# A change to a kernel

A Trainium2 kernel in raw Bass. Each change is traced through the code before it is run; then its result is given, and at the end why.

## The inputs

From the reference program:

~~~python
D_MODEL = 1024
BATCH = 1
SEQ = 1024
DEPTH = 1
MEM_LEN = 256
RWKV_HEAD_DIM = 64
RWKV_WIDTH = D_MODEL // 2
RWKV_HEADS = RWKV_WIDTH // RWKV_HEAD_DIM
DECAY_LORA = 64
ICLR_LORA = 64
GATE_LORA = 160
RWKV_IN = 3 * RWKV_WIDTH + DECAY_LORA + ICLR_LORA + GATE_LORA
RWKV_GN_EPS = 64e-5
DIFF_HEAD_DIM = 64
DIFF_WIDTH = D_MODEL - RWKV_WIDTH
DIFF_HEADS = DIFF_WIDTH // (2 * DIFF_HEAD_DIM)
DIFF_IN = 3 * DIFF_WIDTH
MIX_IN = RWKV_IN + DIFF_IN
Q_BLOCK = 128
CROSS_HEADS = 4
CROSS_HEAD_DIM = D_MODEL // CROSS_HEADS
N_EXPERTS = 32
TOP_K = 4
D_FF_EXPERT = D_MODEL
SWIGLU_LIMIT = 7.0
SWIGLU_ALPHA = 1.702
MOE_BLOCK = 128
NORM_EPS = 1e-5
kernel_name = 'hymba_rwkv7_diffattn_moe_layer'
_drawn_inputs = setup_inputs
def setup_inputs(seed: int = 0) -> dict:
    key = jax.random.key(seed)
    ks = iter(jax.random.split(key, 48))
    f32 = jnp.float32
    L, D, E, F = DEPTH, D_MODEL, N_EXPERTS, D_FF_EXPERT
    C, d = RWKV_WIDTH, DIFF_HEAD_DIM
    def normal(shape, scale):
        return scale * jax.random.normal(next(ks), shape, f32)
    def gain(shape):
        return 1.0 + 0.02 * jax.random.normal(next(ks), shape, f32)
    def uniform(shape, lo, hi):
        return jax.random.uniform(next(ks), shape, f32, lo, hi)
    return {
        'x': normal((BATCH, SEQ, D), 1.0),
        'mem': normal((BATCH, MEM_LEN, D), 1.0),
        'norm_mix_g': gain((L, D)),
        'w_in': normal((L, D, MIX_IN), D ** -0.5),
        'shift_mu': uniform((L, RWKV_IN), 0.0, 1.0),
        'w0': uniform((L, C), -4.0, 1.0),
        'w_decay_up': normal((L, DECAY_LORA, C), 0.5 * DECAY_LORA ** -0.5),
        'a0': normal((L, C), 0.1),
        'w_iclr_up': normal((L, ICLR_LORA, C), ICLR_LORA ** -0.5),
        'w_gate_up': normal((L, GATE_LORA, C), GATE_LORA ** -0.5),
        'k_k': 0.85 + normal((L, C), 0.02),
        'k_a': gain((L, C)),
        'r_k': normal((L, RWKV_HEADS, RWKV_HEAD_DIM), 0.1),
        'lnx_g': gain((L, C)),
        'lnx_b': normal((L, C), 0.01),
        'lambda_q1': normal((L, d), 0.1),
        'lambda_k1': normal((L, d), 0.1),
        'lambda_q2': normal((L, d), 0.1),
        'lambda_k2': normal((L, d), 0.1),
        'subln_g': gain((L, 2 * d)),
        'w_out': normal((L, D, D), D ** -0.5),
        'norm_cross_g': gain((L, D)),
        'norm_mem_g': gain((L, D)),
        'w_cq': normal((L, D, D), D ** -0.5),
        'w_ckv': normal((L, D, 2 * D), D ** -0.5),
        'w_co': normal((L, D, D), D ** -0.5),
        'norm_ffn_g': gain((L, D)),
        'w_router': normal((L, D, E), D ** -0.5),
        'b_router': normal((L, E), 0.01),
        'w1': normal((L, E, D, 2 * F), D ** -0.5),
        'b1': normal((L, E, 2 * F), 0.01),
        'w2': normal((L, E, F, D), F ** -0.5),
        'b2': normal((L, E, D), 0.01),
        'norm_final_g': gain((D,)),
    }
def setup_inputs(seed=0):
    import zlib
    import numpy as np
    out = dict(_drawn_inputs(seed))
    spreads = {}
    factors = {'k_k': 3.499,
     'lnx_b': 6.765,
     'norm_cross_g': 6.26,
     'norm_mem_g': 4.999,
     'b1': 44.927,
     'b2': 51.434,
     'norm_final_g': 8.076,
     'norm_ffn_g': 5.462,
     'b_router': 8.0}
    for name, (base, spread) in spreads.items():
        noise = np.random.default_rng([zlib.crc32(name.encode()), seed]).standard_normal(out[name].shape)
        drawn = base * np.exp(spread * noise) if base else spread * noise
        out[name] = __import__('jax').numpy.asarray(drawn.astype(out[name].dtype))
    for name, factor in factors.items():
        out[name] = (out[name] * factor).astype(out[name].dtype)
    return out
~~~

## The kernel

This version passes the check below. Parts that the changes do not touch are left out, as marked.

~~~python
from contextlib import ExitStack
import numpy as np
import concourse.bass as bass
from concourse import mybir
F32 = mybir.dt.float32
BF16 = mybir.dt.bfloat16
F32R = mybir.dt.float32r
I32 = mybir.dt.int32
U32 = mybir.dt.uint32
ALU = mybir.AluOpType
ACT = mybir.ActivationFunctionType
AX = mybir.AxisListType.X
P = 128
# ... lines 14 to 16 left out
    def __init__(self, sem, names, back=1):
        self.sem, self.names, self.start = sem, names, max(1, back * len(names))
        self.at = 0
    def round(self):
        self.at = 0
    def value(self, name, i=0):
        return i * len(self.names) + self.start + self.names.index(name) + 1
    def step(self, name):
        self.at %= len(self.names)
        assert self.names[self.at] == name, (self.names[self.at], name)
        self.at += 1
        return self.sem, 1
    def so_far(self, i=0):
        return i * len(self.names) + self.start + self.at
    def end(self, rounds=1):
        return rounds * len(self.names) + self.start
class Scope:
    spent = []
    def __init__(self, nc, ctx, name):
        self.nc, self.ctx, self.name = nc, ctx, name
    def sb(self, name, shape, dt=F32):
        return self.ctx.enter_context(self.nc.sbuf_tensor(f"{self.name}_{name}", shape, dt))
    def ps(self, name, shape, dt=F32):
        return self.ctx.enter_context(self.nc.psum_tensor(f"{self.name}_{name}", shape, dt))
    def sem(self, name):
        made = self.nc.alloc_semaphore(f"{self.name}_{name}")
        self.ctx.callback(Scope.spent.append, made)
        return made
    def steps(self, name, names, back=1):
        return Steps(self.sem(name), names, back)
# ... lines 47 to 51 left out
def scope(nc, ctx, name):
    return Scope(nc, ctx, name)
# ... lines 54 to 56 left out
    C.ident = S.sb("ident", [P, P])
    made = S.steps("pool_made", ["zero", "ident"])
    with nc.Block() as block:
        @block.gpsimd
        def _(pool):
            pool.sem_inc(made.sem, made.start)
            pool.memset(C.ident[:], 0.0).then_inc(*made.step("zero"))
            pool.wait_ge(made.sem, made.so_far())
            pool.affine_select(out=C.ident[:], in_=C.ident[:], compare_op=ALU.not_equal,
                               fill=1.0, base=0, pattern=[[-1, P]], channel_multiplier=1).then_inc(*made.step("ident"))
            pool.wait_ge(made.sem, made.end())
def project_channels(nc, name, w, rounds, per, high, low, result, scale=None, mu=None):
    T = 1024
    with ExitStack() as ctx:
        S = scope(nc, ctx, name)
# ... lines 72 to 99 left out
            def _(sp):
                def load(c, i, column):
                    sp.wait_ge(split_high.sem, split_high.value(*before(c, i)))
                    sp.wait_ge(split_low.sem, split_low.value(*before(c, i)))
                    sp.dma_start(raw[:, c % 2], w[:, ds(column, P)]
                                 .rearrange("(k p) n -> p k n", p=P)).then_inc(w_in[c % 2], 16)
                def loads(i):
                    for c in range(per):
                        load(c, i, i * (per * P) + c * P)
                each_round(sp, loads)
                if rounds > 1:
                    load(0, rounds, 0)
# ... lines 112 to 182 left out
    at = 0
    places = []
    for name, source, n in wanted:
        part = vectors[:, at:at + n]
        C.vector[name] = part
# ... lines 188 to 194 left out
    C.qk_scale = S.sb("qk_scale", [P, 2])
    C.cross_scale = S.sb("cross_scale", [P, 2])
    C.lam = S.sb("lam", [P, 1])
    C.lam_in = S.sb("lam_in", [P, 4 * 64])
# ... lines 199 to 201 left out
def front(nc, I, u, pieces, high, low, kv_rows, places, C):
    D, TT = 1024, 8
# ... lines 204 to 209 left out
        S = scope(nc, ctx, "front")
        gains = S.sb("gains", [P, D])
        mem_gains = S.sb("mem_gains", [P, D])
        rows = S.sb("rows", [P, 2, D])
# ... lines 214 to 217 left out
        sums, mean, root, rstd = (S.sb(n, [P, TT + 2]) for n in ("sums", "mean", "root", "rstd"))
# ... lines 219 to 228 left out
        pe_steps = S.steps("pe", ["mem0", "mem1"] + [n for m in range(8) for n in [f"kv{m}"] + [f"turn{t}" for t in turns_after.get(m, [])]] +
                           [f"value{t}" for t in range(TT)])
        act_steps = S.steps("act", ["mem_sum0", "mem_sum1", "mem_root", "mem0", "mem1"] + [f"sum{t}" for t in range(TT)] + ["root"] +
                            [n for m in range(8) for n in [f"kv{m}"] + ([f"split{m - 6}"] if m >= 6 else []) +
                             [f"high{t}" for t in turns_after.get(m, [])]] +
                            ["powers"] + [f"value{t}" for t in range(TT)])
        dve_steps = S.steps("dve", ["mem_mean", "mem_rstd", "mem_rows0", "mem_rows1", "mean", "rstd", "rows0", "rows1"] +
                            [n for t in range(TT) for n in ([f"split{t - 6}"] if t >= 6 else []) + [f"low{t}"] + ([f"rows{t + 2}"] if t + 2 < TT else [])] +
                            ["q_scale", "k_scale", "cross_scale", "product0", "product1", "sums", "difference", "lambda"])
# ... lines 238 to 393 left out
def diff_attention(nc, q, k, v, heads, oT, C):
    H, T, B = 4, 1024, 8
    HIDDEN = -1.0e30
    units = [(b, h) for b in range(B) for h in range(H)]
    N = len(units)
    RING = 3
    with ExitStack() as ctx:
        S = scope(nc, ctx, "attn")
        bias = S.sb("bias", [P, H, T])
# ... lines 403 to 405 left out
        high = S.sb("high", [P, 2, 2])
# ... lines 407 to 409 left out
        square = S.sb("square", [P, 2, P])
# ... lines 411 to 423 left out
        raised = S.steps("raised", ["exp0", "exp1"], back=2)
# ... lines 425 to 427 left out
        rooted = S.sem("rooted")
        scaled = S.steps("scaled", ["block"], back=1)
        crossed = S.steps("crossed", ["block"], back=2)
        stored = S.steps("stored", ["block"], back=2)
        with nc.Block() as block:
            @block.gpsimd
            def _(pool):
                pool.sem_inc(ready.sem, ready.start)
                pool.iota(dist[:], pattern=[[1, T]], base=P - T, channel_multiplier=-1,
                          allow_small_or_imprecise_dtypes=True).then_inc(*ready.step("dist"))
                pool.wait_ge(ready.sem, ready.so_far())
                pool.affine_select(out=dist[:], in_=dist[:], compare_op=ALU.is_ge, fill=HIDDEN * 256,
                                   base=T - P, pattern=[[-1, T]], channel_multiplier=1).then_inc(*ready.step("masked"))
                pool.wait_ge(ready.sem, ready.so_far())
# ... lines 442 to 445 left out
                dve.wait_ge(ready.sem, ready.value("masked"))
# ... lines 447 to 453 left out
                    dve.wait_ge(scored.sem, scored.value("unit", u))
# ... lines 455 to 457 left out
                            dve.wait_ge(turned.sem, turned.value("unit", u - RING))
# ... lines 459 to 503 left out
            def _(act):
# ... lines 505 to 507 left out
                def raise_(u):
# ... lines 509 to 512 left out
                    for c in range(2):
                        act.wait_ge(raised.sem, raised.so_far(u))
                        act.activation(score[:, par, c, 0:n], score[:, par, c, 0:n], ACT.Exp,
                                       bias=high[:, u % 2, c:c + 1],
                                       accum_out=total[:, u % 2, c:c + 1]).then_inc(*raised.step(f"exp{c}"))
                def copy_weights(u):
                    b, h = units[u]
                    n = (b + 1) * P
                    act.wait_ge(turned.sem, turned.value("unit", u))
                    act.wait_ge(valued.sem, valued.value("unit", u - 2))
                    act.copy(flipT[:, u % 2, 0:n], flipped[:, 0:n]).then_inc(*copied.step("weights"))
                def take_values(u):
                    b, h = units[u]
                    taken.round()
                    act.wait_ge(valued.sem, valued.value("unit", u))
                    act.activation(heads[:, b, h * P:(h + 1) * P], values[:, u % 2, 0:P], ACT.Copy,
                                   scale=weight[:, u % 4, 0:1]).then_inc(*taken.step("values"))
                    act.wait_ge(taken.sem, taken.so_far(u))
                    act.activation(square[:, u % 2, :], heads[:, b, h * P:(h + 1) * P], ACT.Square,
                                   accum_out=sums[:, u:u + 1]).then_inc(*taken.step("square"))
# ... lines 533 to 541 left out
                act.activation(mean, mean, ACT.Sqrt).then_inc(rooted, 1)
                for b in range(B):
                    act.wait_ge(crossed.sem, crossed.value("block", b))
                    if b == 0:
                        act.wait_ge(normed.sem, normed.value("gain"))
                    act.activation(oT[:, :, b * P:(b + 1) * P],
                                   flipped[:, (b % 2) * 512:(b % 2 + 1) * 512]
                                   .rearrange("p (h n) -> p h n", h=H),
                                   ACT.Copy, scale=gain[:, 0:1]).then_inc(*stored.step("block"))
                act.wait_ge(stored.sem, stored.end(B))
            @block.tensor
            def _(pe):
# ... lines 554 to 557 left out
                def score_unit(u):
# ... lines 559 to 561 left out
                    for c in range(2):
                        rows = slice(64 * c, 64 * c + 64)
                        for at in range(0, n, 512):
                            to = min(n, at + 512)
                            ins = pe.matmul(scores[:, c, at:to], q[rows, h, b * P:(b + 1) * P], k[rows, h, at:to],
                                            start=True, stop=True)
                    ins.then_inc(*scored.step("unit"))
                def turn_unit(u):
# ... lines 570 to 575 left out
                    ins.then_inc(*turned.step("unit"))
                def apply_unit(u):
# ... lines 578 to 583 left out
                    ins.then_inc(*valued.step("unit"))
                score_unit(0)
                for u in range(N + 2):
                    if u + 1 < N:
                        score_unit(u + 1)
                    if 1 <= u <= N:
                        turn_unit(u - 1)
                    if u >= 2:
                        apply_unit(u - 2)
                for b in range(B):
                    pe.wait_ge(scaled.sem, scaled.value("block", b))
                    pe.wait_ge(stored.sem, stored.value("block", b - 2))
                    for h in range(H):
# ... lines 597 to 762 stand in the diff
    NCH, H, CT = 8, 8, 4
    LEVELS = 7
    with ExitStack() as ctx:
        S = scope(nc, ctx, "chunk")
        early = S.sb("early", [P, 2, CT, P])
        centre, lag = early[:, 0], early[:, 1]
        power = S.sb("power", [P, 3, CT, P])
        ar = S.sb("ar", [P, CT, 2, P])
        kc = S.sb("kc", [P, CT, P])
        bc = S.sb("bc", [P, CT, P])
        vc = S.sb("vc", [P, CT, P])
# ... lines 774 to 777 left out
        corr = S.sb("corr", [P, H, 4, P])
        part = S.sb("part", [P, H, P])
        inv = S.sb("inv", [P, H, P])
        invT = S.sb("invT", [P, H, P])
        prod = corr[:, :, 2, :]
# ... lines 783 to 785 left out
        pairs = S.ps("pairs", [P, 2, 512])
        straight = S.ps("straight", [P, 2, 512])
        crossed = S.ps("crossed", [P, 2, 512])
        mixed = S.ps("mixed", [P, 2, 512])
        groups = range(2)
        level_names = [f"l{l}_{what}{g}" for l in range(1, LEVELS) for what in ("p", "q") for g in groups]
        pe_steps = S.steps("products", ["turn", "bonus"] + [f"corr{h}" for h in range(H)] +
                           ["l0_0", "l0_1", "rhs"] + level_names + ["solve", "state", "y"])
        act_steps = S.steps("act", ["v", "k", "b", "rhs"] +
                            [f"l{l}_p{g}" for l in range(1, LEVELS) for g in groups] + ["solve", "y"])
        pool_steps = S.steps("pool", ["v"] + [f"part{l}" for l in range(LEVELS)])
        dve_steps = S.steps("vector", ["r", "a", "edge", "state_in"] + [f"mask{h}" for h in range(H)] + ["bonus"] +
                            [f"l0_{w}{g}" for g in groups for w in ("t", "s")] +
                            [f"l{l}_{w}{g}" for l in range(1, LEVELS) for g in groups for w in ("s", "t")
                             if not (l == LEVELS - 1 and w == "s")] +
                            ["add0", "add1", "scale0", "scale1"])
# ... lines 802 to 804 left out
        wide = [P, CT, P]
# ... lines 806 to 811 left out
        def half(x, l, n):
            return x.rearrange("p h (b two m) -> p h b two m", two=2, m=2 ** l)[:, :, :, n, :]
        def level(x, g, l):
            return x[:, g, 0:256].rearrange("p (h b m) -> p h b m", h=4, m=2 ** l)
        with nc.Block() as block:
# ... lines 817 to 870 left out
            def _(dve):
# ... lines 872 to 888 left out
                        dve.tensor_tensor(bc[:], kk, av, ALU.mult).then_inc(*ahead_dve.step("b0"))
# ... lines 890 to 899 left out
                def chunk(i, more):
# ... lines 901 to 930 left out
                    for l in range(1, LEVELS):
                        for g in groups:
# ... lines 933 to 935 left out
                            if l < LEVELS - 1:
                                to = half(four(inv, g), l, 0)
                                dve.tensor_tensor(to, to, level(straight, g, l), ALU.add).then_inc(*dve_steps.step(f"l{l}_s{g}"))
                            to = half(four(invT, g), l, 1)
# ... lines 940 to 1046 left out
        S = scope(nc, ctx, "routs")
        rstd = S.sb("rstd", [P, 64])
        rows = S.sb("rows", [P, 2, 512])
        cols = S.sb("cols", [P, 2, 4, P])
        flipped = S.ps("flipped", [P, 2, 512])
        pair = ["even", "odd"]
        mean, variance = S.sb("mean", [P, 64]), S.sb("variance", [P, 64])
        stats = S.steps("stats", ["sum", "mean", "subtract", "squares", "var", "rstd"])
        made_squares, rooted = S.sem("made_squares"), S.sem("rooted")
# ... lines 1056 to 1066 left out
                dve.tensor_reduce(mean[:].rearrange("p (c g) -> p c g", c=4), y, AX, ALU.add).then_inc(*stats.step("sum"))
# ... lines 1068 to 1097 left out
            def _(act):
                act.sem_inc(gained.sem, gained.start)
                act.wait_ge(stats.sem, stats.value("subtract"))
                act.activation(squared, centred, ACT.Square).then_inc(made_squares, 1)
                act.wait_ge(stats.sem, stats.value("var"))
                act.activation(variance[:], variance[:], ACT.Sqrt).then_inc(rooted, 1)
                with act.Fori(0, 4) as i:
                    for j in range(2):
                        act.wait_ge(turned.sem, turned.value(pair[j], i))
                        act.wait_ge(gated.sem, gated.value(pair[j] + "_gate", i - 1))
                        for c in range(4):
                            act.activation(cols[:, j, c, :], flipped[:, j, c * P:(c + 1) * P], ACT.Identity,
                                           bias=C.vector["lnx_b"][:, c:c + 1],
                                           scale=C.vector["lnx_g"][:, c:c + 1]).then_inc(*gained.step(f"{pair[j]}{c}"))
            @block.tensor
            def _(pe):
                pe.sem_inc(turned.sem, turned.start)
                with pe.Fori(0, 4) as i:
                    for j in range(2):
                        pe.wait_ge(scaled.sem, scaled.value(pair[j], i))
                        pe.wait_ge(gained.sem, gained.value(f"{pair[j]}3", i - 1))
                        for c in range(4):
                            ins = pe.transpose(flipped[:, j, c * P:(c + 1) * P], rows[:, j, c * P:(c + 1) * P], C.ident[:])
                        ins.then_inc(*turned.step(pair[j]))
def project_and_norm(nc, name, lhs, w, x, gain, C, load, high, low):
    D, T, COLS, TT = 1024, 1024, 256, 8
# ... lines 1124 to 1126 left out
        S = scope(nc, ctx, name)
# ... lines 1128 to 1131 left out
        rows = S.sb("rows", [P, 2, D])
        junk = S.sb("junk", [P, D])
        sums, mean, root, rstd = (S.sb(n, [P, TT]) for n in ("sums", "mean", "root", "rstd"))
# ... lines 1135 to 1143 left out
        pe_steps = S.steps("pe", cells + [n for s in steps_of for n in ([cell(LAST, s)] if s < TT else []) +
                                          ([f"turn{s - 2}"] if 0 <= s - 2 < TT else [])])
        act_steps = S.steps("act", ["high0", "w0"] + [f"high{t}" for t in range(1, TT)] + [f"w{c}" for c in range(1, PARTS)] +
                            [n for s in steps_of for n in ([f"root{s - 1}"] if 0 <= s - 1 < TT else []) +
                             ([f"sum{s}"] if s < TT else []) + ([f"out{s - 2}"] if 0 <= s - 2 < TT else [])])
        dve_steps = S.steps("dve", ["low0", "w0"] + [f"low{t}" for t in range(1, TT)] + ["w1"] +
                            [n for c in range(LAST) for n in [cell(c, t) for t in range(TT)] + ([f"w{c + 2}"] if c + 2 < PARTS else [])] +
                            [n for s in steps_of for n in ([cell(LAST, s)] if s < TT else []) +
                             ([f"mean{s - 1}"] if 0 <= s - 1 < TT else []) +
                             ([f"rest{s - 3}"] if 0 <= s - 3 < TT else []) +
                             ([f"rstd{s - 1}", f"rows{s - 1}"] if 0 <= s - 1 < TT else [])])
        with nc.Block() as block:
            @block.sync
            def _(sp):
                def part(c):
                    if c >= 2:
                        sp.wait_ge(dve_steps.sem, dve_steps.value(f"w{c - 2}"))
                    sp.dma_start(raw[:, c % 2], w[:, c * COLS:(c + 1) * COLS].rearrange("(k p) n -> p k n", p=P)).then_inc(w_in[c % 2], 16)
                part(0)
                part(1)
                sp.dma_start(gains[:], row_to_all(gain)).then_inc(gain_in, 16)
                for t in range(TT):
                    sp.dma_start(x[:, t * D:(t + 1) * D], load[t * P:(t + 1) * P, :]).then_inc(x_in[t], 16)
                part(2)
                part(3)
# ... lines 1169 to 1291 left out
        def _(sp):
            sp.dma_start(kT.rearrange("p (a b) n -> p a (b n)", b=2), kv_rows[0:4].rearrange("a p n -> p a n")).then_inc(arrived, 16)
            sp.dma_start(v.rearrange("p a b n -> p a (b n)"), kv_rows[4:8].rearrange("a p n -> p a n")).then_inc(arrived, 16)
def cross_attention(nc, qT, kT, v, arrived, oT, C):
    H, M = 4, 256
    with ExitStack() as ctx:
        S = scope(nc, ctx, "cross")
        prob = S.sb("prob", [P, 2, H * M])
        probT = S.sb("probT", [P, 2 * H, P])
        high = S.sb("high", [P, 2, H])
# ... lines 1302 to 1309 left out
        raised = S.steps("raised", [f"exp{h}" for h in range(H)], back=2)
# ... lines 1311 to 1787 left out
def experts(nc, I, h_rows, row_token, y_rows, raw, loaded, R, C):
    D, UNITS = 1024, 8
    LIMIT, ALPHA = 7.0, 1.702
    N, GROUPS = WINDOW, SLOTS // 32
    with ExitStack() as ctx:
# ... lines 1793 to 1824 left out
        with nc.Block() as block:
# ... lines 1826 to 1960 left out
            def _(pe):
                pe.sem_inc(pe_steps.sem, pe_steps.start)
                def window(r, w):
                    pe_steps.round()
                    pe.wait_ge(dve_x.sem, dve_x.value("x", r))
                    for u in range(UNITS):
# ... lines 1967 to 1971 left out
                        for l in range(2):
                            for k in range(8):
                                at = (u % 2) * 256 + l
# ... lines 1975 to 2007 left out
def combine(nc, I, x, y_rows, out, R, C):
    D, TT, SLOTS = 1024, 8, 8
    with ExitStack() as ctx:
        S = scope(nc, ctx, "combine")
        rows = S.sb("rows", [P, SLOTS, D])
# ... lines 2013 to 2016 left out
        gain_in, stored = S.sem("gain_in"), S.sem("stored")
        added = S.steps("added", [f"add{j}" for j in range(TOPK)])
        squared = S.steps("squared", ["sum", "root"], back=1)
        scaled = S.steps("scaled", ["mean", "inverse", "scale"], back=1)
        N = TT * TOPK
        with nc.Block() as block:
            @block.gpsimd
            def _(pool):
                for n in range(N):
                    if n >= SLOTS:
                        pool.wait_ge(added.sem, added.value(f"add{n % TOPK}", n // TOPK - SLOTS // TOPK))
                    pool.indirect_dma_start(rows[:, n % SLOTS, :], None, y_rows[0:WINDOW + TOPK * T_ALL, :],
                                            bass.IndirectOffsetOnAxis(ap=R.row[:, n:n + 1], axis=0)).then_inc(gathered[n % SLOTS], 16)
            @block.vector
            def _(dve):
# ... lines 2032 to 2046 left out
                def scale(t):
                    tile = x[:, t * D:(t + 1) * D]
                    scaled.round()
                    dve.wait_ge(squared.sem, squared.value("sum", t))
                    dve.tensor_scalar(stat[:, 1, t:t + 1], stat[:, 0, t:t + 1], 1.0 / D, EPS, ALU.mult, ALU.add).then_inc(*scaled.step("mean"))
                    dve.wait_ge(squared.sem, squared.value("root", t))
                    dve.reciprocal(stat[:, 3, t:t + 1], stat[:, 2, t:t + 1]).then_inc(*scaled.step("inverse"))
                    dve.wait_ge(scaled.sem, scaled.so_far(t))
                    dve.scalar_tensor_tensor(tile, tile, stat[:, 3, t:t + 1], gains[:], ALU.mult, ALU.mult).then_inc(*scaled.step("scale"))
# ... lines 2056 to 2061 left out
            def _(act):
                act.sem_inc(squared.sem, squared.start)
                for t in range(TT):
                    act.wait_ge(added.sem, added.value(f"add{TOPK - 1}", t))
                    squared.round()
                    act.wait_ge(squared.sem, squared.so_far(t))
                    act.activation(junk[:], x[:, t * D:(t + 1) * D], ACT.Square,
                                   accum_out=stat[:, 0, t:t + 1]).then_inc(*squared.step("sum"))
                    act.wait_ge(scaled.sem, scaled.value("mean", t))
                    act.activation(stat[:, 2, t:t + 1], stat[:, 1, t:t + 1], ACT.Sqrt).then_inc(*squared.step("root"))
            @block.sync
            def _(sp):
                sp.dma_start(gains[:], row_to_all(I["norm_final_g"])).then_inc(gain_in, 16)
                for t in range(TT):
                    sp.wait_ge(scaled.sem, scaled.value("scale", t))
                    sp.dma_start(out[0, t * P:(t + 1) * P, :], x[:, t * D:(t + 1) * D]).then_inc(stored, 16)
                sp.wait_ge(stored, 16 * TT)
# ... lines 2079 to 2082 left out
def build(nc, I, out, stop=99):
    C = Constants()
    Scope.spent = []
    with ExitStack() as top:
        G = scope(nc, top, "g")
# ... lines 2088 to 2091 left out
        yT, oT = across[:, 0:4, :], across[:, 4:8, :]
        w_in = I["w_in"][0]
        with ExitStack() as mix:
            M = scope(nc, mix, "m")
            u = M.sb("u", [P, 12, 1024])
            with ExitStack() as c:
                S = scope(nc, c, "h")
                high, low = S.sb("high", [P, 8, 1024], F32R), S.sb("low", [P, 8, 1024], F32R)
                front(nc, I, u, [across[:, 2 * n:2 * n + 2, :].rearrange("p a (b n) -> p (a b) n", n=256) for n in range(4)],
                      high, low, kv_rows, places, C)
                qk, v = u[:, 0:8, :], u[:, 8:12, :].rearrange("p a (b n) -> p (a b) n", n=512)
                project_channels(nc, "diff_qk", w_in[:, 1824:2848], 2, 4, high, low, qk, scale=C.qk_scale)
                diff_attention(nc, qk[:, 0:4, :], qk[:, 4:8, :], v, yT.rearrange("p a (b n) -> p (a b) n", n=512), oT, C)
                recycle(nc)
                project_channels(nc, "rkv", w_in[:, 0:1536], 3, 4, high, low, u, mu=C.vector["mu"])
                low_rank = yT[:, 1:4, :]
                project_channels(nc, "low", w_in[:, 1536:1920], 1, 3, high, low, low_rank, mu=C.vector["mu"][:, 12:15])
            if stop < 2:
                return
            with ExitStack() as c:
                S = scope(nc, c, "rwkv")
# ... lines 2113 to 2120 stand in the diff
                return
        recycle(nc)
        x = G.sb("x", [P, 8 * 1024])
        with ExitStack() as c:
            H = scope(nc, c, "hc")
            high, low = H.sb("high", [P, 8, 1024], F32R), H.sb("low", [P, 8, 1024], F32R)
            project_and_norm(nc, "w_out", across, I["w_out"][0], x, I["norm_cross_g"][0], C, load=I["x"][0], high=high, low=low)
            S = scope(nc, c, "cr")
            kT = S.sb("kT", [P, 8, 256])
            v = S.sb("v", [P, 4, 2, 256])
            qT = S.sb("qT", [P, 8, 1024])
            arrived = S.sem("arrived")
            reload_keys_values(nc, kv_rows, kT[:], v[:], arrived)
            project_channels(nc, "cross_q", I["w_cq"][0], 2, 4, high, low, qT, scale=C.cross_scale)
# ... lines 2135 to 2138 left out
        R = Constants()
        R.gate = G.sb("gate", [P, 8 * TOPK])
# ... lines 2141 to 2147 left out
        R.bias = G.sb("bias", [P, 24, NE])
# ... lines 2149 to 2176 left out
~~~

## The check

Each version is built for the chip and then run in the instruction-level simulator with its race detector on. The run must end, and the outputs must be finite and agree with the reference within bounds. A version can fail by a data race, a semaphore race, a deadlock, NaN or inf, wrong values, a read of memory that it has not written, or a refusal by the build. The simulator fills memory that was never written with NaN and refuses most reads of bytes that still belong to an earlier tile. The race detector takes semaphore waits and drains, with what follows from them, as order. Queue order serves between TensorE's matmuls and transposes, except in the row-tile case below; on another engine it does not order a compute instruction's write after an earlier compute instruction's read, whatever the distance. It also counts as data races, when nothing orders them, two engines on one PSUM bank and 32-partition quadrant, reads included; two matmuls from different row tiles of one tiling mode into one bank and quadrant; and two Pool instructions in which different Q7 cores both read or both write the same 16 partitions, the cores being counted from each operand's start partition. A wait on an engine's compute instruction covers its earlier compute instructions. Most reads of SBUF or PSUM bytes last written under another tensor's name are refused, padding included.

## Change 1, to the kernel above

~~~diff
--- before.py
+++ after.py
@@ -597,166 +597,195 @@
                         ins = pe.transpose(flipped[:, (b % 2) * 512 + h * P:(b % 2) * 512 + (h + 1) * P],
                                            heads[:, b, h * P:(h + 1) * P], C.ident[:])
                     ins.then_inc(*crossed.step("block"))
-def rwkv_low_rank(nc, I, low, sig, a, gate, masks, C):
-    T = 1024
+def rwkv_gates_keys(nc, I, low, u, sig, a, gate, kkn, fall, masks, C):
+    T, HEADS, QUARTER = 1024, 8, 256
     with ExitStack() as ctx:
-        S = scope(nc, ctx, "lora")
+        S = scope(nc, ctx, "keys")
         up_wa = S.sb("up_wa", [P, 512])
         up_g = S.sb("up_g", [P, 512])
         up_g2 = S.sb("up_g2", [32, 512])
+        square = S.sb("square", [P, 2, T])
+        grow = S.sb("grow", [P, 2, T])
+        restart = S.sb("restart", [P, T])
+        other = S.sb("other", [P, 4])
+        gather = S.sb("gather", [P, 16, 32])
+        spread = S.sb("spread", [32, 16, P])
+        root = S.sb("root", [32, QUARTER])
         raised = S.ps("raised", [P, 2, T])
+        norm = S.ps("norm", [32, 512])
+        wide = S.ps("wide", [P, T])
+        corr, level, blocks = masks
         up_in = S.sem("up_in")
-        names = ["xwa", "xg", "xg2"]
-        bent = S.steps("bent", names)
-        lifted = S.steps("lifted", ["unit"], back=2)
-        stored = S.steps("stored", ["unit"], back=2)
-        rows = {"xwa": P, "xg": P, "xg2": 32}
-        corr, level, blocks = masks
-        made = S.steps("masks_made", ["corr1", "corr2", "corr3", "corr4", "corr5", "zero", "b0", "b1", "b2"] +
-                       [f"l{l}_{w}" for l in range(7) for w in ("one", "low", "high")])
+        masked = S.steps("masks", ["gather0", "gather1", "gather2", "spread0", "spread1", "spread2", "corr1", "corr2", "corr3", "corr4", "corr5", "zero", "b0", "b1", "b2"] +
+                         [f"l{l}_{w}" for l in range(7) for w in ("one", "low", "high")])
+        grown = S.sem("grown")
+        pe_steps = S.steps("pe", [n for c in range(4) for n in (f"pair{c}", f"sum{c}")] + [f"gate{n}" for n in range(4)] +
+                           [f"wide{c}" for c in range(4)])
+        act_steps = S.steps("act", ["xwa", "square0", "square1", "xg", "xg2", "sig0", "a0", "square2", "sig1", "a1", "square3", "sig2", "a2", "sig3", "a3",
+                                    "root", "gate0", "gate1", "gate2", "gate3"])
+        dve_steps = S.steps("dve", ["ones", "zeros", "other"] + [f"k{c}" for c in range(4)] +
+                            [n for c in range(2) for n in (f"scan{c}", f"grow{c}")] + ["scan2", "scan3", "floor", "inverse", "grow2", "grow3"] +
+                            [f"kkn{c}" for c in range(4)])
         with nc.Block() as block:
-            @block.gpsimd
-            def _(pool):
-                pool.sem_inc(made.sem, made.start)
-                pool.memset(corr[:], 1.0).then_inc(*made.step("corr1"))
-                for n in range(4):
-                    pool.wait_ge(made.sem, made.so_far())
-                    pool.affine_select(out=corr[:, n, :], in_=corr[:, n, :], compare_op=ALU.is_ge, fill=0.0,
-                                       base=-1 if n % 2 == 0 else 0, pattern=[[1, P]], channel_multiplier=-1).then_inc(*made.step(f"corr{n + 2}"))
-                pool.memset(level[:], 0.0).then_inc(*made.step("zero"))
-                pool.memset(blocks[:], 0.0).then_inc(*made.step("b0"))
-                pool.wait_ge(made.sem, made.so_far())
-                pool.memset(blocks[0:64, 0:64], 1.0).then_inc(*made.step("b1"))
-                pool.memset(blocks[64:128, 64:128], 1.0).then_inc(*made.step("b2"))
-                for l in range(7):
-                    m, n = 2 ** l, P // 2 ** (l + 1)
-                    second = level[:, l, :].rearrange("p (b h r) -> p b h r", h=2, r=m)[:, :, 1, :]
-                    pool.wait_ge(made.sem, made.so_far())
-                    pool.memset(second, 1.0).then_inc(*made.step(f"l{l}_one"))
-                    pool.wait_ge(made.sem, made.so_far())
-                    pool.affine_select(out=second, in_=second, compare_op=ALU.is_ge, fill=0.0, base=0,
-                                       pattern=[[-2 * m, n], [0, m]], channel_multiplier=1).then_inc(*made.step(f"l{l}_low"))
-                    pool.wait_ge(made.sem, made.so_far())
-                    pool.affine_select(out=second, in_=second, compare_op=ALU.is_ge, fill=0.0, base=m - 1,
-                                       pattern=[[2 * m, n], [0, m]], channel_multiplier=-1).then_inc(*made.step(f"l{l}_high"))
-                pool.wait_ge(made.sem, made.so_far())
             @block.sync
             def _(sp):
                 sp.dma_start(up_wa[0:64, :], I["w_decay_up"][0]).then_inc(up_in, 16)
                 sp.dma_start(up_wa[64:128, :], I["w_iclr_up"][0]).then_inc(up_in, 16)
                 sp.dma_start(up_g[:], I["w_gate_up"][0][0:P, :]).then_inc(up_in, 16)
                 sp.dma_start(up_g2[:], I["w_gate_up"][0][P:160, :]).then_inc(up_in, 16)
+            @block.gpsimd
+            def _(pool):
+                pool.sem_inc(masked.sem, masked.start)
+                pool.memset(gather[:], 1.0).then_inc(*masked.step("gather0"))
+                pool.wait_ge(masked.sem, masked.so_far())
+                pool.affine_select(out=gather[:], in_=gather[:], compare_op=ALU.is_ge, fill=0.0, base=0,
+                                   pattern=[[P, 16], [-64, 32]], channel_multiplier=1).then_inc(*masked.step("gather1"))
+                pool.wait_ge(masked.sem, masked.so_far())
+                pool.affine_select(out=gather[:], in_=gather[:], compare_op=ALU.is_ge, fill=0.0, base=63,
+                                   pattern=[[-P, 16], [64, 32]], channel_multiplier=-1).then_inc(*masked.step("gather2"))
+                pool.wait_ge(masked.sem, masked.so_far())
+                pool.memset(spread[:], 0.0).then_inc(*masked.step("spread0"))
+                for b in range(2):
+                    pool.wait_ge(masked.sem, masked.so_far())
+                    pool.affine_select(out=spread[:, :, b * 64:(b + 1) * 64], in_=spread[:, :, b * 64:(b + 1) * 64], compare_op=ALU.not_equal,
+                                       fill=1.0, base=-b, pattern=[[-2, 16], [0, 64]], channel_multiplier=1).then_inc(*masked.step(f"spread{b + 1}"))
+                pool.wait_ge(masked.sem, masked.so_far())
+                pool.memset(corr[:], 1.0).then_inc(*masked.step("corr1"))
+                for n in range(4):
+                    pool.wait_ge(masked.sem, masked.so_far())
+                    pool.affine_select(out=corr[:, n, :], in_=corr[:, n, :], compare_op=ALU.is_ge, fill=0.0,
+                                       base=-1 if n % 2 == 0 else 0, pattern=[[1, P]], channel_multiplier=-1).then_inc(*masked.step(f"corr{n + 2}"))
+                pool.memset(level[:], 0.0).then_inc(*masked.step("zero"))
+                pool.memset(blocks[:], 0.0).then_inc(*masked.step("b0"))
+                pool.wait_ge(masked.sem, masked.so_far())
+                pool.memset(blocks[0:64, 0:64], 1.0).then_inc(*masked.step("b1"))
+                pool.memset(blocks[64:128, 64:128], 1.0).then_inc(*masked.step("b2"))
+                pool.wait_ge(masked.sem, masked.so_far())
+                for c in range(2):
+                    pool.wait_ge(dve_steps.sem, dve_steps.value(f"grow{c}"))
+                    pool.wait_ge(act_steps.sem, act_steps.value(f"square{c}"))
+                    pool.tensor_tensor(u[:, 4 + c, :], u[:, 4 + c, :], grow[:, c % 2, :], ALU.mult).then_inc(grown, 1)
+                for l in range(7):
+                    m, n = 2 ** l, P // 2 ** (l + 1)
+                    second = level[:, l, :].rearrange("p (b h r) -> p b h r", h=2, r=m)[:, :, 1, :]
+                    pool.wait_ge(masked.sem, masked.so_far())
+                    pool.memset(second, 1.0).then_inc(*masked.step(f"l{l}_one"))
+                    pool.wait_ge(masked.sem, masked.so_far())
+                    pool.affine_select(out=second, in_=second, compare_op=ALU.is_ge, fill=0.0, base=0,
+                                       pattern=[[-2 * m, n], [0, m]], channel_multiplier=1).then_inc(*masked.step(f"l{l}_low"))
+                    pool.wait_ge(masked.sem, masked.so_far())
+                    pool.affine_select(out=second, in_=second, compare_op=ALU.is_ge, fill=0.0, base=m - 1,
+                                       pattern=[[2 * m, n], [0, m]], channel_multiplier=-1).then_inc(*masked.step(f"l{l}_high"))
+                pool.wait_ge(masked.sem, masked.so_far())
+                for c in range(2, 4):
+                    pool.wait_ge(dve_steps.sem, dve_steps.value(f"grow{c}"))
+                    pool.wait_ge(act_steps.sem, act_steps.value(f"square{c}"))
+                    pool.tensor_tensor(u[:, 4 + c, :], u[:, 4 + c, :], grow[:, c % 2, :], ALU.mult).then_inc(grown, 1)
+                pool.wait_ge(masked.sem, masked.so_far())
+                pool.wait_ge(grown, 4)
             @block.tensor
             def _(pe):
-                pe.sem_inc(lifted.sem, lifted.start)
+                pe.sem_inc(pe_steps.sem, pe_steps.start)
                 pe.wait_ge(up_in, 64)
-                pe.wait_ge(bent.sem, bent.value("xg2"))
-                for n in range(12):
-                    kind, ct = n // 4, n % 4
-                    pe.wait_ge(stored.sem, stored.value("unit", n - 2))
-                    cols = slice(ct * P, (ct + 1) * P)
+                pe.wait_ge(act_steps.sem, act_steps.value("xwa"))
+                def lift_gate(n):
+                    if n >= 2:
+                        pe.wait_ge(act_steps.sem, act_steps.value(f"gate{n - 2}"))
                     for half in range(2):
-                        to = raised[:, n % 2, half * 512:(half + 1) * 512]
                         at = slice(half * 512, (half + 1) * 512)
-                        if kind < 2:
+                        pe.matmul(raised[:, n % 2, at], up_g[:, n * P:(n + 1) * P], low[:, 1, at], start=True, stop=False)
+                        ins = pe.matmul(raised[:, n % 2, at], up_g2[:, n * P:(n + 1) * P], low[0:32, 2, at], start=False, stop=True)
+                    ins.then_inc(*pe_steps.step(f"gate{n}"))
+                for c in range(4):
+                    cols = slice(c * P, (c + 1) * P)
+                    if c >= 1:
+                        pe.wait_ge(act_steps.sem, act_steps.value(f"a{c - 1}"))
+                    for half in range(2):
+                        at = slice(half * 512, (half + 1) * 512)
+                        for kind in range(2):
                             part = slice(64 * kind, 64 * kind + 64)
-                            ins = pe.matmul(to, up_wa[part, cols], low[part, 0, at], start=True, stop=True)
-                        else:
-                            pe.matmul(to, up_g[:, cols], low[:, 1, at], start=True, stop=False)
-                            ins = pe.matmul(to, up_g2[:, cols], low[0:32, 2, at], start=False, stop=True)
-                    ins.then_inc(*lifted.step("unit"))
+                            ins = pe.matmul(raised[:, kind, at], up_wa[part, cols], low[part, 0, at], start=True, stop=True)
+                    ins.then_inc(*pe_steps.step(f"pair{c}"))
+                    if c == 0:
+                        pe.wait_ge(masked.sem, masked.value("spread2"))
+                    pe.wait_ge(act_steps.sem, act_steps.value(f"square{c}"))
+                    for q in range(4):
+                        ins = pe.matmul(norm[:, 0:QUARTER], gather[:, 4 * q + c, :], square[:, c % 2, q * QUARTER:(q + 1) * QUARTER],
+                                        start=(c == 0 and q == 0), stop=(c == 3 and q == 3))
+                    ins.then_inc(*pe_steps.step(f"sum{c}"))
+                pe.wait_ge(act_steps.sem, act_steps.value("a3"))
+                for n in range(4):
+                    lift_gate(n)
+                pe.wait_ge(dve_steps.sem, dve_steps.value("inverse"))
+                for c in range(4):
+                    if c >= 1:
+                        pe.wait_ge(dve_steps.sem, dve_steps.value(f"kkn{c - 1}"))
+                    for q in range(4):
+                        ins = pe.matmul(wide[:, q * QUARTER:(q + 1) * QUARTER], spread[:, 4 * q + c, :], root[:], start=True, stop=True)
+                    ins.then_inc(*pe_steps.step(f"wide{c}"))
             @block.scalar
             def _(act):
-                act.sem_inc(bent.sem, bent.start)
-                act.sem_inc(stored.sem, stored.start)
-                for n, name in enumerate(names):
-                    r = 64 if n == 0 else rows[name]
-                    act.activation(low[0:r, n, :], low[0:r, n, :], ACT.Tanh if n == 0 else ACT.Sigmoid).then_inc(*bent.step(name))
-                for n in range(12):
-                    kind, ct = n // 4, n % 4
-                    act.wait_ge(lifted.sem, lifted.value("unit", 11 if n >= 10 else n))
-                    if kind < 2:
-                        base = C.vector["w0" if kind == 0 else "a0"][:, ct:ct + 1]
-                        ins = act.activation((sig, a)[kind][:, ct, :], raised[:, n % 2, :], ACT.Sigmoid, bias=base)
-                    else:
-                        ins = act.copy(gate[:, ct, :], raised[:, n % 2, :])
-                    ins.then_inc(*stored.step("unit"))
-                act.wait_ge(stored.sem, stored.end(12))
-def rwkv_keys(nc, u, a, sig, kkn, fall, blocks, C):
-    T = 1024
-    with ExitStack() as ctx:
-        S = scope(nc, ctx, "keys")
-        square = S.sb("square", [P, 2, T])
-        root = S.sb("root", [P, 2, T])
-        grow = S.sb("grow", [P, 2, T])
-        restart = S.sb("restart", [P, T])
-        other = S.sb("other", [P, 4])
-        norm = S.ps("norm", [P, 2, T])
-        made = S.steps("made", ["ones", "zeros", "other"])
-        grown = S.sem("grown")
-        squared = S.steps("squared", ["square"], back=2)
-        summed = S.steps("summed", ["sum"], back=2)
-        rooted = S.steps("rooted", ["root"], back=2)
-        keyed = S.steps("keyed", ["scan", "grow", "k", "floor", "inverse", "kkn"])
-        with nc.Block() as block:
-            @block.scalar
-            def _(act):
-                act.sem_inc(squared.sem, squared.start)
-                act.sem_inc(rooted.sem, rooted.start)
-                for c in range(4):
+                act.sem_inc(act_steps.sem, act_steps.start)
+                def squares(c):
                     if c >= 2:
-                        act.wait_ge(summed.sem, summed.value("sum", c - 2))
+                        act.wait_ge(pe_steps.sem, pe_steps.value(f"sum{c - 2}"))
                     act.activation(square[:, c % 2, :], u[:, 4 + c, :], ACT.Square,
-                                   scale=C.vector["k_k"][:, c:c + 1]).then_inc(*squared.step("square"))
-                for c in range(4):
-                    act.wait_ge(summed.sem, summed.value("sum", c))
-                    act.wait_ge(keyed.sem, keyed.value("kkn", c - 2)) if c >= 2 else None
-                    act.activation(root[:, c % 2, :], norm[:, c % 2, :], ACT.Sqrt).then_inc(*rooted.step("root"))
-            @block.tensor
-            def _(pe):
-                pe.sem_inc(summed.sem, summed.start)
-                for c in range(4):
-                    pe.wait_ge(squared.sem, squared.value("square", c))
-                    pe.wait_ge(rooted.sem, rooted.value("root", c - 2))
-                    for half in range(2):
-                        ins = pe.matmul(norm[:, c % 2, half * 512:(half + 1) * 512], blocks[:],
-                                        square[:, c % 2, half * 512:(half + 1) * 512], start=True, stop=True)
-                    ins.then_inc(*summed.step("sum"))
+                                   scale=C.vector["k_k"][:, c:c + 1]).then_inc(*act_steps.step(f"square{c}"))
+                def lifts(c):
+                    act.wait_ge(pe_steps.sem, pe_steps.value(f"pair{c}"))
+                    act.activation(sig[:, c, :], raised[:, 0, :], ACT.Sigmoid, bias=C.vector["w0"][:, c:c + 1]).then_inc(*act_steps.step(f"sig{c}"))
+                    act.activation(a[:, c, :], raised[:, 1, :], ACT.Sigmoid, bias=C.vector["a0"][:, c:c + 1]).then_inc(*act_steps.step(f"a{c}"))
+                act.activation(low[0:64, 0, :], low[0:64, 0, :], ACT.Tanh).then_inc(*act_steps.step("xwa"))
+                squares(0)
+                squares(1)
+                act.activation(low[:, 1, :], low[:, 1, :], ACT.Sigmoid).then_inc(*act_steps.step("xg"))
+                act.activation(low[0:32, 2, :], low[0:32, 2, :], ACT.Sigmoid).then_inc(*act_steps.step("xg2"))
+                lifts(0)
+                squares(2)
+                lifts(1)
+                squares(3)
+                lifts(2)
+                lifts(3)
+                act.wait_ge(pe_steps.sem, pe_steps.value("sum3"))
+                act.activation(root[:], norm[:, 0:QUARTER], ACT.Sqrt).then_inc(*act_steps.step("root"))
+                for n in range(4):
+                    act.wait_ge(pe_steps.sem, pe_steps.value(f"gate{n}"))
+                    act.copy(gate[:, n, :], raised[:, n % 2, :]).then_inc(*act_steps.step(f"gate{n}"))
+                act.wait_ge(act_steps.sem, act_steps.end())
             @block.vector
             def _(dve):
-                dve.sem_inc(made.sem, made.start)
-                dve.memset(restart[:], 1.0).then_inc(*made.step("ones"))
-                dve.wait_ge(made.sem, made.so_far())
-                dve.memset(restart[:].rearrange("p (c n) -> p c n", n=P)[:, :, 0:1], 0.0).then_inc(*made.step("zeros"))
-                dve.tensor_scalar(other[:], C.vector["k_a"], -1.0, 1.0, ALU.mult, ALU.add).then_inc(*made.step("other"))
-                dve.wait_ge(made.sem, made.so_far())
-                dve.sem_inc(keyed.sem, keyed.start)
+                dve.sem_inc(dve_steps.sem, dve_steps.start)
+                dve.memset(restart[:], 1.0).then_inc(*dve_steps.step("ones"))
+                dve.wait_ge(dve_steps.sem, dve_steps.so_far())
+                dve.memset(restart[:].rearrange("p (c n) -> p c n", n=P)[:, :, 0:1], 0.0).then_inc(*dve_steps.step("zeros"))
+                dve.tensor_scalar(other[:], C.vector["k_a"], -1.0, 1.0, ALU.mult, ALU.add).then_inc(*dve_steps.step("other"))
                 for c in range(4):
-                    keyed.round()
-                    k = u[:, 4 + c, :]
-                    dve.tensor_tensor_scan(fall[:, c, :], restart[:], sig[:, c, :], 0.0, ALU.mult, ALU.add).then_inc(*keyed.step("scan"))
+                    dve.tensor_scalar(kkn[:, c, :], u[:, 4 + c, :], C.vector["k_k"][:, c:c + 1], None, ALU.mult).then_inc(*dve_steps.step(f"k{c}"))
+                dve.wait_ge(dve_steps.sem, dve_steps.so_far())
+                def scan(c):
+                    dve.wait_ge(act_steps.sem, act_steps.value(f"sig{c}"))
+                    dve.tensor_tensor_scan(fall[:, c, :], restart[:], sig[:, c, :], 0.0, ALU.mult, ALU.add).then_inc(*dve_steps.step(f"scan{c}"))
+                def grows(c):
+                    dve.wait_ge(act_steps.sem, act_steps.value(f"a{c}"))
                     if c >= 2:
                         dve.wait_ge(grown, c - 1)
                     dve.tensor_scalar(grow[:, c % 2, :], a[:, c, :], C.vector["k_a"][:, c:c + 1],
-                                      other[:, c:c + 1], ALU.mult, ALU.add).then_inc(*keyed.step("grow"))
-                    dve.wait_ge(keyed.sem, keyed.so_far(c))
-                    dve.tensor_scalar(kkn[:, c, :], k, C.vector["k_k"][:, c:c + 1], None, ALU.mult).then_inc(*keyed.step("k"))
-                    dve.wait_ge(keyed.sem, keyed.so_far(c))
-                    dve.wait_ge(squared.sem, squared.value("square", c))
-                    dve.wait_ge(rooted.sem, rooted.value("root", c))
-                    dve.tensor_scalar(root[:, c % 2, :], root[:, c % 2, :], 1e-12, None, ALU.max).then_inc(*keyed.step("floor"))
-                    dve.wait_ge(keyed.sem, keyed.so_far(c))
-                    dve.reciprocal(root[:, c % 2, :], root[:, c % 2, :]).then_inc(*keyed.step("inverse"))
-                    dve.wait_ge(keyed.sem, keyed.so_far(c))
-                    dve.tensor_tensor(kkn[:, c, :], kkn[:, c, :], root[:, c % 2, :], ALU.mult).then_inc(*keyed.step("kkn"))
-                    dve.wait_ge(keyed.sem, keyed.so_far(c))
-            @block.gpsimd
-            def _(pool):
+                                      other[:, c:c + 1], ALU.mult, ALU.add).then_inc(*dve_steps.step(f"grow{c}"))
+                for c in range(2):
+                    scan(c)
+                    grows(c)
+                scan(2)
+                scan(3)
+                dve.wait_ge(act_steps.sem, act_steps.value("root"))
+                dve.tensor_scalar(root[:], root[:], 1e-12, None, ALU.max).then_inc(*dve_steps.step("floor"))
+                dve.wait_ge(dve_steps.sem, dve_steps.so_far())
+                dve.reciprocal(root[:], root[:]).then_inc(*dve_steps.step("inverse"))
+                grows(2)
+                grows(3)
                 for c in range(4):
-                    pool.wait_ge(keyed.sem, keyed.value("k", c))
-                    pool.wait_ge(squared.sem, squared.value("square", c))
-                    pool.tensor_tensor(u[:, 4 + c, :], u[:, 4 + c, :], grow[:, c % 2, :], ALU.mult).then_inc(grown, 1)
-                    pool.wait_ge(grown, c + 1)
+                    dve.wait_ge(pe_steps.sem, pe_steps.value(f"wide{c}"))
+                    dve.tensor_tensor(kkn[:, c, :], kkn[:, c, :], wide[:], ALU.mult).then_inc(*dve_steps.step(f"kkn{c}"))
+                dve.wait_ge(dve_steps.sem, dve_steps.end())
 KAPPA = float(np.exp(-0.5))
 def rwkv_chunks(nc, u, a, sig, kkn, fall, masks, outputs, C):
     corr_mask, level_mask, blocks = masks
@@ -2113,8 +2142,7 @@
                 masks = (S.sb("corr_mask", [P, 4, P], BF16), S.sb("level_mask", [P, 7, P], BF16), S.sb("head_blocks", [P, P]))
                 sig, a = S.sb("sig", [P, 4, 1024]), S.sb("a", [P, 4, 1024])
                 kkn, fall = S.sb("kkn", [P, 4, 1024]), S.sb("fall", [P, 4, 1024])
-                rwkv_low_rank(nc, I, low_rank, sig, a, yT, masks, C)
-                rwkv_keys(nc, u, a, sig, kkn, fall, masks[2], C)
+                rwkv_gates_keys(nc, I, low_rank, u, sig, a, yT, kkn, fall, masks, C)
                 rwkv_chunks(nc, u, a, sig, kkn, fall, masks, u[:, 4:8, :], C)
                 rwkv_outputs(nc, u[:, 4:8, :], a[:], u[:, 0:4, :], yT, C)
             if stop < 4:
~~~

### Trace

1. The hunks, in order.
   - The `rwkv_low_rank` and `rwkv_keys` blocks merge into one `rwkv_gates_keys` scope. New SBUF: `gather` [P,16,32], `spread` [32,16,P], `root` [32,256]. PSUM: `raised` 4 banks, `norm` 1, `wide` 2.
   - Semaphores become `up_in`, `masks`, `grown`, `pe`, `act`, `dve`; `made`, `bent`, `lifted`, `stored`, `squared`, `summed`, `rooted`, `keyed` go.
   - Pool: builds gather and spread, keeps the masks, and does the four `u[:, 4 + c, :]` multiplies around the level masks.
   - PE: pairs, sums, gates, wides.
   - ACT: squares, lifts, one root, gates.
   - DVE: k, scan, grow, floor, inverse, kkn.
   - The call passes `low_rank` as `low` and `yT` as `gate`.

2. Space. PSUM takes 4 + 1 + 2 = 7 banks of 8. The scope's SBUF per partition is 2 + 2 + 2 + 8 + 8 + 4 + 2 + 8 + 1 KiB, about 37 KiB. The later chunk scope's printed tensors (early 4, power 6, ar 4, kc/bc/vc 6, corr 16, part/inv/invT 12) come to 48 KiB beside the same outer tensors, so this scope is not the peak.

3. Do the step lists match the issue order? ACT issues xwa, square0, square1, xg, xg2, sig0, a0, square2, sig1, a1, square3, sig2, a2, sig3, a3, root, gate0..3: the list of 20. DVE issues ones, zeros, other, k0..3, scan0, grow0, scan1, grow1, scan2, scan3, floor, inverse, grow2, grow3, kkn0..3: it matches. PE issues pair/sum 0..3, gate0..3, wide0..3: it matches. Pool issues gather0..2, spread0..2, corr1..5, zero, b0..b2, then the levels: it matches. No `step` assertion fires.

4. Values of gather and spread. The gather selects keep 1 where p + 128j - 64m lies in 0..63, so m = 2j + (p >= 64), with j = 4q + c in 0..15 and m in 0..31. Spread fills 1 where m - 2j - b = 0, so half b takes row 2j + b. Column block q of `wide` then gets the inverse norm of its own quarter and head. At c=3, q=3, j=15 reaches rows 30 and 31, the last ones. Correct.

5. Accumulation in `norm[:, 0:QUARTER]`: `start` only at c=0, q=0, then 15 adds on the same columns and the same quadrant. The pair matmuls issued between them write `raised`, other banks, so no `first_mm` clears these bits; the Trainium skill's PSUM page limits the clear to the bank and the quadrants written. Rows unrelated to one matmul receive zero.

6. Row tiles. In a pair, kind 0 (partitions 0-63) writes banks 0 and 1 of `raised`, and kind 1 (64-127) writes banks 2 and 3. No bank meets two 64-row tiles. A gate uses a 128-row then a 32-row matmul into one bank, which are different modes. `wide` always uses rows 0-31.

7. Can the engines wait in a circle? pair0 needs xwa; sum0 needs spread2 and square0; lifts(0) needs pair0; square2 needs sum0; pair1 needs a0; sum1 needs square1; square3 needs sum1. In the middle: pair2 needs a1, sum2 needs square2, pair3 needs a2, sum3 needs square3. Last: root needs sum3, gate2 on PE needs ACT gate0, gate3 needs ACT gate1, inverse needs root, and wide0 needs inverse. Pool's first two products need grow0 and grow1, and spread2 is issued ahead of them. grow2 waits `grown` 1 and grow3 waits 2, both from the first Pool pair. No cycle.

8. Does Pool overwrite `u[:, 4 + c, :]` before its other readers? ACT's square c is waited by name. DVE's k0..k3 precede grow{c} on DVE, and the wait on grow{c} covers them. The slot `grow[:, 0]` is rewritten at c=2 only after `grown` reaches 1. Closed.

9. DVE hazards: `other`, `zeros` and k0..3 are covered by the `so_far` wait before the scans. Floor to inverse has its wait. PE reads `root` after inverse. PE rewrites `wide` after kkn{c-1}. Each is covered.

10. Reuse of `raised`: pair c waits a{c-1}, which covers sig{c-1}. Gates start after a3. gate2 rewrites slot 0 after ACT's gate0. The PSUM side is ordered.

11. What does ACT's gate copy write in SBUF? `low_rank = yT[:, 1:4, :]`, and the call passes `yT` as `gate`. Hence `low[:, 0]` is `yT[:, 1]`, `low[:, 1]` is `yT[:, 2]` and `low[:, 2]` is `yT[:, 3]`. `gate[:, n, :]` is `yT[:, n]`.
   - n=0 writes `yT[:, 0]`, outside low.
   - n=1 writes `low[:, 0]`, whose readers, the pairs, completed before a3.
   - n=2 writes `low[:, 1]`. Every `lift_gate(n)` reads it in `low[:, 1, at]`, gate 3 included.
   - n=3 writes `low[:, 2]` after PE's gate3, the last reader.

12. Is gate 3's read ordered before ACT's copy 2? ACT waits only `pe_steps.value(f"gate{n}")`, at n=2 gate2. With 12 PE names the start is 12: gate2 is index 10, value 23, while gate3 is value 24. PE's gate3 waits ACT's gate1 and not gate2, so after value 23 the PE streams `low[:, 1, 0:512]` and `[512:1024]` for gate 3 while ACT writes those same bytes. No reverse order exists either: PE's gate3 does not wait for ACT's gate2. The removed code had `lifted.value("unit", 11 if n >= 10 else n)`, which held copies 2 and 3 until the last gate matmul; that condition left with the block. Nothing in the new ACT block replaces it.

13. Is it real on the schedule? ACT's copy 2 becomes ready at PE gate2's completion, just as gate 3 is issued or running. The Trainium skill's overview says the engines run in parallel and synchronize only through semaphores. The detector takes only waits and drains, with what follows from them, as order between engines, so it has an unordered read and write here, whatever the timing.

14. Weighing. The step lists, arithmetic, banks and wait graph hold. The single fault is ACT's write of `yT[:, 2]` against PE's gate 3 read of the same bytes as `low[:, 1]`. The pair is unordered on every schedule. Wrong gate values could follow, but the race itself is met first. The forecast is a data race in SBUF.

Verdict before the run: it fails with a data race (chance of passing: 3 in 100).

### Result

The version failed with a data race.

~~~text
RaceCondition: Single-core race (core 0)
WRITE(g_across) without proper synchronization with prior op READ(g_across) which is PE instruction #2157, but this WRITE is only synchronized with PE instructions through #2156.
Prior Instruction I-3819 :  PE Matmult wait:S[keys_act]>=38 out=[dt.float32@keys_raised_set+1024:[[2048, 128], [1, 512]]] in=[dt.float32@g_across_set+2048:[[8192, 128], [1, 512]], dt.float32@keys_up_g_set+384:[[512, 128], [1, 128]]] start_tensor_calc=True stop_tensor_calc=False tile_size=(128, 128) tile_position=(0, 0) 
Current Instruction I-3874 : ACT TensorCopy wait:S[keys_pe]>=27 out=[dt.float32@g_across_set+2048:[[8192, 128], [1, 1024]]] in=[dt.float32@keys_raised_set:[[2048, 128], [1, 1024]]]  update:S[keys_act]++1
~~~

## Trying a fix

Step 12 found it: the read is gate 3's first matmul (`up_g`+384), the write copy 2 into `g_across`+2048. The PE list has 16 names, not 12, so `gate2` is 27, the printed `keys_pe` wait, and `gate3` 28. Copies 2 and 3 must wait for `gate3`.

~~~diff
--- before.py
+++ after.py
@@ -750,5 +750,5 @@
                 act.activation(root[:], norm[:, 0:QUARTER], ACT.Sqrt).then_inc(*act_steps.step("root"))
                 for n in range(4):
-                    act.wait_ge(pe_steps.sem, pe_steps.value(f"gate{n}"))
+                    act.wait_ge(pe_steps.sem, pe_steps.value(f"gate{3 if n >= 2 else n}"))
                     act.copy(gate[:, n, :], raised[:, n % 2, :]).then_inc(*act_steps.step(f"gate{n}"))
                 act.wait_ge(act_steps.sem, act_steps.end())
~~~

Copies 2 and 3 now follow the last readers of `low[:, 1]` and `low[:, 2]`. Copy 1 needs only the pairs finished, which `a3` already orders. No circle arises: PE's `gate3` waits for ACT's `gate1`, never for copy 2. Space and step counts stay the same. The remaining risk is a fault that the race stopped from showing, in `wide`, the `kkn` products or the values, where the recount finds none. Chance of passing: 89 in 100.

The patched version passed the check.

The run confirms that one ACT wait was the only fault this check finds; the patched version was not run on a chip. The patch cures the fault and keeps the merged scope. It gives up only the overlap of copy 2 with PE's gate 3. The shared bytes forbid that overlap until gate 3's second `up_g` matmul is done; the `up_g2` matmul after it does not read them. Copy 3 already waited for `gate3`, so its order is unchanged. The printed lines show no other place to mend.

## Why change 1 failed

The deciding rule is the check's: waits, with what follows from them, give order between engines. The Trainium skill's overview also says that engines run in parallel and synchronize only through semaphores. A chip could therefore read overwritten inputs for the last gate tile and give wrong values (not run).

Before the change, `11 if n >= 10 else n` in the ACT wait held the last two gate copies until the final gate unit was done.

The trace in hindsight. The forecast was right. Steps 11 and 12 decided it: the alias of `gate` and `low`, then the missing wait between gate 3's read and copy 2.

Step 12 is false in its count of PE names, and so in its start and both values, as the try says. Its index 10 is right, and the argument does not depend on the error.

The patched version differs from the failing one only in this wait, so under this check what steps 3 to 10 cleared hid no other failure.

To carry over. When blocks are merged and a wait condition with a special case for the last units disappears, check whether the output view aliases an input that later units still read, and that each overwriting copy is ordered after the last reader of its bytes, by its own wait or by what follows from earlier ones.
